# A change to a kernel

A Trainium2 kernel in raw Bass. Each change is traced through the code before it is run; then its result is given, and at the end why.

## The inputs

From the reference program:

~~~python
D_MODEL = 1024
BATCH = 1
SEQ = 256
DEPTH = 2
HEAD_DIM = 64
NSA_HEADS = 8
NSA_GROUPS = 2
NSA_HPG = NSA_HEADS // NSA_GROUPS
CMP_LEN = 32
CMP_STRIDE = 16
CMP_HIDDEN = 256
SEL_BLK = 64
N_SEL = 16
WINDOW = 512
DSA_HEADS = 8
DSA_KV_RANK = 128
IDX_HEADS = 8
IDX_DIM = 64
DSA_TOPK = 256
DIFF_HEADS = 8
DIFF_DIM = 64
D_FF = 4 * D_MODEL
NUM_BUCKETS = 32
MAX_DISTANCE = 128
REL_HEADS = NSA_HEADS + DSA_HEADS
QBLK = 128
N_EVEN = (DEPTH + 1) // 2
N_ODD = DEPTH // 2
ALPHA = (2 * DEPTH) ** 0.25
BETA = (8 * DEPTH) ** -0.25
NEG_INF = -1e30
BIG = 1e9
EPS = 1e-5
NSA_Q = NSA_HEADS * HEAD_DIM
NSA_KV = 2 * NSA_GROUPS * HEAD_DIM
NSA_GATE = NSA_HEADS * 3
DSA_Q = DSA_HEADS * HEAD_DIM
EVEN_SIZES = (NSA_Q, NSA_KV, NSA_KV, NSA_KV, NSA_GATE, DSA_Q, DSA_KV_RANK, IDX_HEADS * IDX_DIM, IDX_DIM, IDX_HEADS)
EVEN_IN = sum(EVEN_SIZES)
EVEN_OUT = NSA_Q + DSA_HEADS * HEAD_DIM
ODD_IN = 3 * DIFF_HEADS * 2 * DIFF_DIM
ODD_OUT = DIFF_HEADS * 2 * DIFF_DIM
DEPTH_2 = 1
CONV_W = 5
def setup_inputs(seed=0):
    out = dict(first_inputs(seed))
    for name, value in second_inputs(seed + 1).items():
        if name != "x":
            out[name + "_2"] = value
    return out
def setup_inputs(seed=0):
    import zlib
    import numpy as np
    out = dict(_drawn_inputs(seed))
    spreads = {}
    factors = {'nsa_pe_k': 19.988,
     'dsa_kv_norm': 8.0,
     'diff_subln': 8.0,
     'dn_out_norm_2': 11.687,
     'q_norm_2': 27.356,
     'k_norm_2': 27.284,
     'norm_mix_post_2': 3.6,
     'norm_mlp_pre_2': 13.642,
     'norm_mlp_post_2': 51.804}
    for name, (base, spread) in spreads.items():
        noise = np.random.default_rng([zlib.crc32(name.encode()), seed]).standard_normal(out[name].shape)
        drawn = base * np.exp(spread * noise) if base else spread * noise
        out[name] = __import__('jax').numpy.asarray(drawn.astype(out[name].dtype))
    for name, factor in factors.items():
        out[name] = (out[name] * factor).astype(out[name].dtype)
    return out
~~~

## The kernel

This version passes the check below. Parts that the changes do not touch are left out, as marked.

~~~python
import math
from contextlib import ExitStack
from functools import partial
import numpy as np
import concourse.bass as bass
from concourse import mybir
F32 = mybir.dt.float32
F32R = mybir.dt.float32r
ALU = mybir.AluOpType
ACT = mybir.ActivationFunctionType
AX_X = mybir.AxisListType.X
ROOTS = "natural_log_exp_and_others"
P = 128
D = 1024
KT = D // P
SEQ = 256
QT = SEQ // P
# ... lines 18 to 27 left out
CMP_LEN, CMP_STRIDE = 32, 16
NCMP = (SEQ - CMP_LEN) // CMP_STRIDE + 1
SCALE = 64 ** -0.5
EXP_MAX = 80.0
HALF = 64
UC = 3 * P
SLOT = 2048
# ... lines 35 to 37 left out
KW = SLOT // D
N_UP = DFF // CW
# ... lines 40 to 43 left out
ALL = slice(0, SEQ)
def tok(t):
    return slice(t * P, (t + 1) * P)
# ... lines 47 to 57 left out
    at = np.where(dist >= 0, t5_bucket(dist), NUM_BUCKETS)
# ... lines 59 to 85 left out
def columns(inputs):
    turn = lambda a: np.asarray(a).reshape(-1, P).T
    return np.ascontiguousarray(np.concatenate([
        np.eye(P, dtype=np.float32), turn(inputs["c"]), turn(inputs["ada_b"]), turn(inputs["ln_g"]),
# ... lines 90 to 92 left out
class Signal:
# ... lines 94 to 99 left out
    def stage(self, name):
# ... lines 101 to 104 left out
    def up(self, *name):
        self.counts[self.on] += 1
        if name:
            self.also(*name)
        return self.sems[self.on], 1
    def also(self, *name):
        here = (self.sems[self.on], self.counts[self.on])
        assert self.counting or self.told[name][1] == here[1], name
        self.told[name] = here
    def at(self, *name):
        return self.told.get(name, (None, 1)) if self.counting else self.told[name]
# ... lines 116 to 122 left out
    def up(self, name):
        if name not in self.sems:
            self.sems[name] = self.ctx.enter_context(self.nc.semaphore(f"in_{name}"))
        self.counts[name] = self.counts.get(name, 0) + 1
        return self.sems[name], 16
    def at(self, name, times=1):
        return self.sems.get(name), 16 * times
class Banks:
# ... lines 131 to 136 left out
    def take(self, e, name, signal, *told, hold=False):
        i = self.free.pop(0)
        if self.emptied[i] is not None:
            of, what = self.emptied[i]
            e.wait_ge(*of.at(*what))
        self.emptied[i] = (signal, told)
        self.by_name[name] = i
        if not hold:
            self.free.append(i)
        return self.t[i]
    def give(self, name):
        self.free.append(self.by_name[name])
    def put_last(self, name):
        self.free.append(self.free.pop(self.free.index(self.by_name[name])))
    def of(self, name):
        return self.t[self.by_name.get(name, 0)]
# ... lines 153 to 157 left out
        self.nc, self.base, self.end = nc, 16512, 229344
        self.at, self.top = 0, 0
    def take(self, name, *shape, rows=P, dtype=F32, at=None):
        n = int(np.prod(shape))
        if at is None:
            at, self.at = self.at, self.at + -(-n // 8) * 8
        assert self.base + 4 * (at + n) <= self.end, (name, at, n, (self.end - self.base) // 4)
        self.top = max(self.top, at + n)
        t = self.nc.alloc_sbuf_tensor_at(name, [P, n], dtype, offset=self.base + 4 * at)
        a = t[0:rows, :]
        if len(shape) == 2:
            return a.rearrange("p (a b) -> p a b", a=shape[0])
        if len(shape) == 3:
            return a.rearrange("p (a b c) -> p a b c", a=shape[0], b=shape[1])
        return a
# ... lines 173 to 181 left out
    for step in range(N_UP + LAG):
# ... lines 183 to 207 left out
    name, layer, kind, at, n = piece
# ... lines 209 to 212 left out
def program(nc, I, out):
    ctx = ExitStack()
    with ctx:
        mem = Memory(nc)
        pe, act, vec, pool = (Signal(nc, ctx, n) for n in ("tensor", "scalar", "vector", "gpsimd"))
        landed = Landed(nc, ctx)
        ps = Banks(nc, ctx)
# ... lines 220 to 256 left out
        bias = mem.take("bias", 16, SEQ)
        ln_at = mem.at
# ... lines 259 to 265 left out
        relu_tmp = mem.take("relu_tmp", 2, 512)
        phase_base = mem.at
        qT = mem.take("qT", 4, SEQ)
        dqT = mem.take("dqT", 4, SEQ)
# ... lines 270 to 276 stand in the diff
        v_sw = mem.take("v_sw", QT, SEQ)
        gates = mem.take("gates", QT, 24)
        ckv = mem.take("ckv", QT, P)
        ckvT = mem.take("ckvT", SEQ)
        iw = mem.take("iw", QT, 8)
        kvn_row = mem.take("kvn_row", P, at=relu_at + 864)
        top8 = mem.take("top8", QT, 8)
        gel = mem.take("gel", 2, 2, 30)
        kcT = mem.take("kcT", 2, NCMP)
        v_cmp = mem.take("v_cmp", 2, HALF)
# ... lines 287 to 293 stand in the diff
        sq = mem.take("sq", QT, P, at=spare_at + 2 * NB * UC)
        bc = mem.take("bc", QT * 8, NCMP, at=spare_at + 2 * NB * UC + 256)
        blk = mem.take("blk", 2, 16, 30, at=spare_at)
        hid = mem.take("hid", 2, SEQ, rows=30, at=spare_at + 960)
# ... lines 298 to 304 stand in the diff
        highs.append(mem.take("high2", SLOT, dtype=F32R, at=phase_base + 4640))
        lows.append(mem.take("low2", SLOT, dtype=F32R, at=phase_base + 4640 + SLOT))
        late_at = phase_base + 160
        LATE = 9
        all_masks = mem.take("masks", 6 * P + (2 * JOIN + 1) * HALF, at=late_at)
        masks = all_masks[:, 0:6 * P].rearrange("p (a b) -> p a b", a=6)
        half_masks = all_masks[:, 6 * P:].rearrange("p (a b) -> p a b", a=2 * JOIN + 1)
        after = late_at + (6 + 2 * LEVELS) * P
# ... lines 313 to 316 left out
        EV, EV_OUT, MLP0 = 0, 8, 12
        OD = MLP0 + 2 * N_UP
        OD_OUT, MLP1 = OD + 12, OD + 16
        IN2 = MLP1 + 2 * N_UP
        OUT2 = IN2 + 11
        MLP2 = OUT2 + 4
        assert len(WEIGHTS) == MLP2 + 2 * N_UP
        PLACE, BEFORE = [], []
        for c in range(len(WEIGHTS)):
            may = range(2 if c < MLP0 or IN2 + 9 <= c < MLP2 else 3)
            held = {i: max([b for b in range(c) if PLACE[b] == i], default=-1) for i in may}
            PLACE.append(min(may, key=lambda i: held[i]))
            BEFORE.append(held[PLACE[c]])
        w = lambda *c: [("w", i) for i in c]
        ada = lambda l, j: [("ada", l, j, 0), ("ada", l, j, 1)]
        raw_ = lambda *name: [("raw", name if len(name) > 1 else name[0])]
        def mlp_loads(base, beside):
            got = w(base, base + 1)
            for step in range(2 * N_UP - 2):
                got += w(base + 2 + step)
# ... lines 337 to 368 left out
        def low_made(c):
            return vec.at("low", c)
# ... lines 371 to 376 left out
        def round_weights(e, c):
            e.wait_ge(*ring_landed(("w", c)))
            if BEFORE[c] >= 0:
                e.wait_ge(*pe.at("used", BEFORE[c]))
            e.activation(weights(c)[0], in_ring(("w", c)), ACT.Copy).then_inc(*act.up("high", c))
        def lower_weights(e, c):
            high, low = weights(c)
            e.wait_ge(*act.at("high", c))
            e.tensor_tensor(low, in_ring(("w", c)), high.bitcast(F32), ALU.subtract).then_inc(*vec.up("low", c))
# ... lines 386 to 390 left out
        def feature_product3(e, w, c0, src, toks, out_):
            for k in range(KT):
                last = split_mm(e, out_, (w[0][:, k, c0:c0 + P], w[1][:, k, c0:c0 + P]),
                                (src[0][:, k, toks], src[1][:, k, toks]), k == 0, k == KT - 1)
            return last
        def token_product3(e, w, n_cols, src, toks, out_):
            for k in range(KT):
                last = split_mm(e, out_, (src[0][:, k, toks], src[1][:, k, toks]),
                                (w[0][:, k, 0:n_cols], w[1][:, k, 0:n_cols]), k == 0, k == KT - 1)
            return last
        def feature_product(e, w, c0, m, src, toks, out_):
            n = w.shape[1]
            for k in range(n):
                last = e.matmul(out_, w[:, k, c0:c0 + m], src[:, k, toks], start=k == 0, stop=k == n - 1)
            return last
        def token_product(e, w, c0, n_cols, src, toks, out_):
            n = w.shape[1]
            for k in range(n):
                last = e.matmul(out_, src[:, k, toks], w[:, k, c0:c0 + n_cols], start=k == 0, stop=k == n - 1)
            return last
        def rsqrt(e, dst, src, scale, eps, *told):
            n = src.shape[0]
            e.activation(dst, src, ACT.Ln, bias=eps[0:n, 0:1], scale=scale).then_inc(*act.up())
# ... lines 414 to 427 left out
        def ada_half(e, l, j, kc):
# ... lines 429 to 431 left out
            if kc == 0 and n >= 2:
                e.wait_ge(*pe.at("ada_sum", n - 2))
# ... lines 434 to 441 left out
        def ada_sum(e, l, j):
            n = ADA_N[l, j]
            acc = ada_acc[:, n % 2, :]
            b = ps.take(e, ("ada", n), vec, "ada_put", n)
            e.wait_ge(*vec.at("ada", l, j, 1))
            if j // 2 in (2, 5):
                m = e.matmul(b[:, :], ones, acc, start=True, stop=True)
            else:
                for i in range(4):
                    m = e.matmul(b[:, i:i + 1], acc[:, i * P:(i + 1) * P], ones[:, 0:1], start=True, stop=True)
            m.then_inc(*pe.up("ada_sum", n))
        def ada_put(e, l, j):
            n, part, half = ADA_N[l, j], j // 2, j % 2
            b = ps.of(("ada", n))
            e.wait_ge(*pe.at("ada_sum", n))
            if part in (2, 5):
                rows = gate_rows[:, part // 3, half_cols(half)]
                e.wait_ge(*landed.at(f"gate{part // 3}", l + 1))
                e.scalar_tensor_tensor(rows, b[:, :], 1.0, rows, ALU.add, ALU.add).then_inc(*vec.up("ada_put", n))
            else:
                which = {0: 0, 1: 1, 3: 2, 4: 3}[part]
                e.tensor_tensor(ada_cols[:, which, half * 4:half * 4 + 4], b[:, 0:4], col("ada_b", l * 48 + j * 4, 4),
                                ALU.add).then_inc(*vec.up("ada_put", n))
# ... lines 465 to 478 left out
            e.tensor_tensor(mod_cols[:, 1, :], mod_cols[:, 0, :], col("ln_b", ln * KT, KT), ALU.mult).then_inc(*vec.up())
# ... lines 480 to 482 left out
            e.tensor_tensor(mod_cols[:, 0, :], mod_cols[:, 0, :], col("ln_g", ln * KT, KT), ALU.mult).then_inc(*vec.up(*told))
        HALVES = (slice(0, HALF), slice(HALF, P))
        PARTS = ((0, slice(0, P)), (1, slice(P, UC)))
        def project(e, c, dst, n=2):
# ... lines 487 to 715 left out
        def ev_vector(e):
# ... lines 717 to 736 left out
            e.wait_ge(*landed.at("xT"))
# ... lines 738 to 747 left out
            e.wait_ge(*landed.at("kvn"))
            for t in range(QT):
                c = e.scalar_tensor_tensor(ckv[:, t, :], ps.of("kv")[:, tok(t)], stats[:, 0, 4 + t:5 + t], kvn_row,
                                           ALU.mult, ALU.mult)
                c.then_inc(*(vec.up("ckv") if t else vec.up()))
# ... lines 753 to 803 left out
            for par in range(2):
                e.wait_ge(*pe.at("cmp", par))
                e.scalar_tensor_tensor(pc[:, par::2, 0:NCMP], ps.of(("cmp", par))[:, 0:SEQ].rearrange("p (a n) -> p a n", n=32)[:, :, 0:NCMP],
                                       SCALE, bc[:, par::2, :], ALU.mult, ALU.add).then_inc(*vec.up("cmp", par))
# ... lines 808 to 812 left out
            e.tensor_tensor(z, z, cst[:, 0, :].unsqueeze(2).broadcast_to([P, QT * 8, NCMP]), ALU.subtract).then_inc(
# ... lines 814 to 824 left out
            e.tensor_tensor(z, z, cst[:, 3, :].unsqueeze(2).broadcast_to([P, QT * 8, NCMP]), ALU.mult).then_inc(
                *vec.up("pc"))
        def compress_gpsimd(e, kv):
            h_, g_ = hid[0:30, 0, :], hid[0:30, 1, :]
            e.wait_ge(*act.at("hidden", kv))
            e.tensor_tensor(g_, h_, h_, ALU.mult).then_inc(*pool.up())
# ... lines 831 to 833 left out
            e.tensor_tensor(g_, g_, h_, ALU.mult).then_inc(*pool.up())
            e.wait_ge(*pool.now())
            e.tensor_scalar(g_, g_, -EXP_MAX / 2, None, ALU.max).then_inc(*pool.up("gelu", kv))
        def ev_gpsimd(e):
            pool.stage("ev")
            e.wait_ge(*vec.at("isc", 7, 1))
            for c in (slice(0, P), slice(2 * P, UC)):
                a = e.affine_select(out=isc[:, c], in_=isc[:, c], compare_op=ALU.is_ge, fill=NEG, base=0,
# ... lines 842 to 846 left out
            e.tensor_scalar(gates, gates, -EXP_MAX, None, ALU.max).then_inc(*pool.up("gates"))
            e.memset(pc, 0.0).then_inc(*pool.up())
            e.wait_ge(*vec.at("ckv"))
# ... lines 850 to 865 stand in the diff
            for mp in range(2):
                e.matmul(ps.of(("unit", u + mp))[:, 0:P], lhs(mp, 0), rhs(mp, tok(0)), start=True, stop=True)
            for mp in range(2):
                m = e.matmul(ps.of(("unit", u + mp))[:, P:UC], lhs(mp, 1), rhs(mp, ALL), start=True, stop=True)
                m.then_inc(*pe.up("logits", u + mp))
        def unit_logits_vector(e, u, scale, bias0, bias1, slot_free):
            z, st, b = z_of(u), st_of(u), ps.of(("unit", u))
            e.wait_ge(*pe.at("logits", u))
            if slot_free:
                e.wait_ge(*slot_free)
            e.scalar_tensor_tensor(z[:, 0:P], b[:, 0:P], scale, bias0, ALU.mult, ALU.add).then_inc(*vec.up("z0", u))
            e.scalar_tensor_tensor(z[:, P:UC], b[:, P:UC], scale, bias1, ALU.mult, ALU.add).then_inc(*vec.up("z", u))
            e.wait_ge(*vec.at("z0", u))
            e.tensor_reduce(st[:, 0:1], z[:, 0:P], AX_X, ALU.max, negate=True).then_inc(*vec.up())
            e.wait_ge(*vec.at("z", u))
            e.tensor_reduce(st[:, 1:2], z[:, P:UC], AX_X, ALU.max, negate=True).then_inc(*vec.up("max", u))
        def unit_logits_scalar(e, u):
            z, st = z_of(u), st_of(u)
            e.wait_ge(*vec.at("max", u))
            for t, c in PARTS:
                x = e.activation(z[:, c], z[:, c], ACT.Exp, bias=st[:, t:t + 1], accum_out=st[:, 2 + t:3 + t])
                x.then_inc(*(act.up("e", u) if t else act.up()))
# ... lines 888 to 893 left out
        def unit_turn_tensor(e, u, by):
            z = z_of(u)
            b = ps.take(e, ("turn", u), act, "pT", u)
            e.wait_ge(*by.at("p", u))
            for i in range(3):
                m = e.transpose(b[:, tok(i)], z[:, tok(i)], ident)
            m.then_inc(*pe.up("turn", u))
        def unit_turn_scalar(e, u, slot_free):
            e.wait_ge(*pe.at("turn", u))
            if slot_free:
                e.wait_ge(*slot_free)
            e.activation(pT_of(u), ps.of(("turn", u))[:, 0:UC], ACT.Copy).then_inc(*act.up("pT", u))
        def head_out_scalar(e, i, name, stage):
            e.wait_ge(*pe.at(*name))
            e.activation(oH[:, i, :], ps.of(name)[:, 0:SEQ], ACT.Copy).then_inc(*act.up("o_high", stage, i))
        def head_out_vector(e, i, name, stage):
            e.wait_ge(*act.at("o_high", stage, i))
            e.tensor_tensor(oL[:, i, :], ps.of(name)[:, 0:SEQ], oH[:, i, :].bitcast(F32), ALU.subtract).then_inc(
                *vec.up("o", stage, i))
        def out_begin(e, tag):
# ... lines 914 to 922 stand in the diff
                                 (w_[0][:, kk, cs], w_[1][:, kk, cs]), first and kk == 0, last and kk == KW - 1)
                    if last and kk == KW - 1 and half == 0:
                        m.then_inc(*pe.up("out_half", tag, t))
            return m
        def out_step(e, tag, c, src, first):
            e.wait_ge(*low_made(c))
            for t in range(QT):
                m = out_multiply(e, tag, c, src, t, first, False)
            m.then_inc(*pe.up("used", c))
        def out_tail(e, tag, cs, srcs, second=None):
            for t in range(QT):
                if t == 0:
                    e.wait_ge(*low_made(cs[0]))
                out_multiply(e, tag, cs[0], srcs[0], t, False, False).then_inc(*pe.up("tail", tag, t))
                if t == QT - 1:
                    pe.also("used", cs[0])
                if t == 0:
                    e.wait_ge(*low_made(cs[1]))
                    if second:
                        e.wait_ge(*second)
                out_multiply(e, tag, cs[1], srcs[1], t, False, True).then_inc(*pe.up("out", tag, t))
            pe.also("used", cs[1])
        heads_of = lambda i: [(oH[:, k, :], oL[:, k, :]) for k in range(KW * i, KW * i + KW)]
        NSA = [(2 * i + r, branch) for i in range(4) for branch in range(2) for r in range(2)]
        DSA0 = len(NSA)
        BRANCH = ((k_sel, 0), (k_win, P))
        SELECTS = {2: ((0, 0), (0, 1)), 4: ((1, 0), (1, 1)), 5: ((2, 0), (2, 1)), 6: ((3, 0), (3, 1))}
        for i in range(8):
# ... lines 951 to 987 stand in the diff
                    project(e, 6, "dq0")
                elif d < 3:
                    if d == 1:
                        e.wait_ge(*low_made(7))
                    b = ps.take(e, ("dq1", d - 1), act, "dq1", d - 1)
                    feature_product3(e, weights(7), (d - 1) * P, x_split, ALL, b[:, 0:SEQ]).then_inc(
# ... lines 994 to 1105 stand in the diff
            e.wait_ge(*vec.at("taken", r - 1, t))
            e.max(top8[:, t, :], taken[:, c]).then_inc(*vec.up("top", r, t))
        def select_replace(e, r, t):
            c = PARTS[t][1]
            e.wait_ge(*vec.at("top", r, t))
            e.match_replace(taken[:, c], top8[:, t, :], taken[:, c], REPLACED).then_inc(*vec.up("taken", r, t))
        def attention_vector(e):
            def coefficient(u):
                if u < 0:
                    return
                st = st_of(u)
                e.wait_ge(*act.at("e", u))
                if u >= DSA0:
                    e.reciprocal(st[:, 4:6], st[:, 2:4]).then_inc(*vec.up("coef", u))
                    return
                h, branch = NSA[u]
                e.reciprocal(st[:, 4:6], st[:, 2:4]).then_inc(*vec.up("sums", u))
                e.wait_ge(*vec.at("sums", u))
                e.tensor_tensor(st[:, 4:6], st[:, 4:6], gates[:, :, 3 * h + 1 + branch], ALU.mult).then_inc(
                    *vec.up("coef", u))
            def mask_bias(h):
                if h < 8:
                    if h >= 2:
                        e.wait_ge(*vec.at("z", DSA0 + h - 2))
                    e.tensor_tensor(dbias[:, h % 2, 0:P], bias[:, 8 + h, P:SEQ], taken[:, 0:P], ALU.add).then_inc(
                        *vec.up("dbias", h))
            def sparse_logits_vector(h):
                e.wait_ge(*vec.at("dbias", h))
# ... lines 1134 to 1142 stand in the diff
                    vec.also("taken", -1, 1)
                rounds = SELECTS.get(u, ())
                for r, t in rounds:
                    select_largest(e, r, t)
                coefficient(u - 1)
                for r, t in rounds:
                    select_replace(e, r, t)
                if u in (1, 3):
                    lower_weights(e, 7 + u // 2)
                if u == 14:
                    for t in range(2):
                        e.wait_ge(*vec.at("taken", 7, t))
# ... lines 1155 to 1184 stand in the diff
            def mask_bias(h):
                e.tensor_tensor(dbias[:, h % 2, P:UC], bias[:, 8 + h, :], taken[:, P:UC], ALU.add).then_inc(
                    *pool.up("dbias", h))
            for u in range(DSA0 + 8):
                if u == 14:
                    e.wait_ge(*vec.at("mask"))
                    mask_bias(0)
                    mask_bias(1)
                h = u - DSA0 + 2
                if 2 <= h < 8:
                    e.wait_ge(*vec.at("z", DSA0 + h - 2))
                    mask_bias(h)
                unit_scale_gpsimd(e, u)
        def features_tensor(e, tag, t, src, by, rows=P, ready=None):
# ... lines 1199 to 1204 left out
        def feature_puts(e, by, tag, t, i, dst, at, scale, shift, rows):
            e.wait_ge(*pe.at("T", tag, t, i))
            for k in range(4):
                kk = 4 * i + k
                src, o = ps.of(("T", tag, t, i))[:, k * P:k * P + rows], dst[:, kk, at:at + rows]
# ... lines 1210 to 1221 left out
        def feature_high(e, by, tag, t, i, dst, halves_, at, rows=P):
# ... lines 1223 to 1225 left out
        def feature_low(e, tag, t, i, dst, halves_, at, rows=P):
# ... lines 1227 to 1241 left out
        def norm_scalar(e, tag, c0):
            g, b = mod_cols[:, 0, :], mod_cols[:, 1, :]
            for t in range(QT):
# ... lines 1245 to 1248 left out
                e.activation(n_tok[:, t, 0:512], y_tmp[:, t, 0:512], ACT.Identity, scale=rstd, bias=shift).then_inc(
# ... lines 1250 to 1294 left out
        def new_residual(e, tag, ln_uses, t):
            x_, n_ = x_tok[:, t, :], n_tok[:, t, :]
            if t == 0:
                e.wait_ge(*landed.at("ln_rows", 2 * ln_uses))
# ... lines 1299 to 1308 left out
        def mlp_tensor(e, tag, base, between, beside={}):
# ... lines 1310 to 1331 left out
            last = (N_UP - 2, N_UP - 1)
            out_tail(e, tag, [down_at(base, i) for i in last], [u_of(i) for i in last])
        def mlp_scalar(e, tag, base, tmp, beside={}):
# ... lines 1335 to 1354 left out
        def mlp_vector(e, tag, base, tmp, between, beside={}):
# ... lines 1356 to 1375 left out
        PAIRS = 3
# ... lines 1377 to 1394 left out
        def diff_tensor(e):
# ... lines 1396 to 1409 left out
            for step in range(STEPS):
# ... lines 1411 to 1422 left out
                if 0 <= h < 8:
# ... lines 1424 to 1427 left out
                    b, p_ = ps.of(("o2", i)), pT_of(u)
                    vh = slice(h % 2 * P, (h % 2 + 1) * P)
                    o, v_ = b[:, h % 2 * SEQ:(h % 2 + 1) * SEQ], lambda t: v2[:, 2 * (i % PAIRS) + t, vh]
# ... lines 1431 to 1579 left out
        mem.at = after_cols
# ... lines 1581 to 1597 left out
        mem.at = two_at
# ... lines 1599 to 1615 left out
        mem.at = phase_base + 4640
# ... lines 1617 to 1630 left out
        mem.at = after_cols
# ... lines 1632 to 1915 left out
        def by_half(b, rows, n, at=0, groups=4):
# ... lines 1917 to 1923 left out
        before = {(0, 0): (0, 2), (0, 1): (0, 0), (1, 1): (1, 2), (1, 0): (1, 1)}
        def delta_tensor(e, d, t, first):
            C, back, cols_, real, v_ = of_chunk(d, t)
# ... lines 1927 to 2037 left out
        def delta_scalar(e, d, t, first):
            C, back, cols_, real, v_ = of_chunk(d, t)
# ... lines 2040 to 2097 left out
        def delta_vector(e, d, t, first):
            C, back, cols_, real, v_ = of_chunk(d, t)
# ... lines 2100 to 2214 left out
        AXIAL = [(pair, t) for pair in range(4) for t in range(QT)]
        def axial_tensor(e):
# ... lines 2217 to 2234 left out
            for step in range(len(AXIAL) + 2):
                u = step - 2
                if u >= 0:
                    pair, t = AXIAL[u]
# ... lines 2239 to 2263 left out
                if u < len(AXIAL):
                    pair, t = AXIAL[u]
# ... lines 2266 to 2273 left out
        def axial_scalar(e):
# ... lines 2275 to 2295 left out
            for step in range(len(AXIAL) + 2):
# ... lines 2297 to 2302 left out
                if 0 <= u < len(AXIAL):
                    if u >= 2:
                        e.wait_ge(*pe.at("avalues", u - 2))
                    for i in range(2):
                        b, p_ = ps.of(("aturn", u, i)), paT[u % 2][:, i, :]
# ... lines 2308 to 2313 left out
                if u < len(AXIAL):
                    pair, t = AXIAL[u]
# ... lines 2316 to 2364 left out
        def axial_vector(e):
# ... lines 2366 to 2368 left out
            for step in range(len(AXIAL) + 2):
# ... lines 2370 to 2378 left out
                if u < len(AXIAL):
                    pair, t = AXIAL[u]
# ... lines 2381 to 2506 left out
        def tensor(e):
# ... lines 2508 to 2510 left out
            norm_tensor(e, "y0")
            pe.stage("mlp0")
            for t in range(QT):
                for i in range(2):
                    e.wait_ge(*vec.at("h", "y0", t, i))
# ... lines 2516 to 2589 left out
        def gpsimd(e):
# ... lines 2591 to 2593 left out
            pool.stage("two")
            in_gpsimd(e)
        def row_loads(e, ln):
            if ln:
                e.wait_ge(*vec.at("x", ("y0", "m0", "y1")[ln - 1], QT - 1))
            else:
                e.wait_ge(*vec.at("o", "dsa", 7))
            for i, name in enumerate(("ln_g", "ln_b")):
                e.dma_start(ln_rows[:, i, :], I[name][ln // 2, ln % 2].partition_broadcast(P)).then_inc(*landed.up("ln_rows"))
        def early_loads(e):
            e.dma_start(hT, I["xT"][:, :, :]).then_inc(*landed.up("xT"))
# ... lines 2605 to 2611 stand in the diff
            for t in range(QT):
                e.dma_start(x_tok[:, t, :], I["x"][0, tok(t), :]).then_inc(*landed.up("x_tok"))
        def late_loads(e):
            e.wait_ge(*pe.at("out", "y1", QT - 1))
            e.dma_start(all_masks, I["square_masks"][:, :]).then_inc(*landed.up("late"))
            e.dma_start(a_log_row, I["a_log_2"][0].rearrange("a b -> (a b)").partition_broadcast(P)).then_inc(*landed.up("late"))
            e.dma_start(dtb_row, I["dt_bias_2"][0].rearrange("a b -> (a b)").partition_broadcast(P)).then_inc(*landed.up("late"))
            e.dma_start(qk_norm_row[:, 0, :], I["q_norm_2"][0].partition_broadcast(P)).then_inc(*landed.up("late"))
            e.dma_start(qk_norm_row[:, 1, :], I["k_norm_2"][0].partition_broadcast(P)).then_inc(*landed.up("late"))
            e.dma_start(meta_x, I["meta_tokens_2"][:, :]).then_inc(*landed.up("late"))
            for t in range(3):
                r = TT_ROWS[t]
                e.dma_start(rope[0:r, t, :], I["rope_tables"][t * P:t * P + r, :]).then_inc(*landed.up("late"))
        def post_mix_load(e):
            for d in range(2):
                e.wait_ge(*pe.at("s", (d, 2)))
            e.dma_start(post_mix, I["norm_mix_post_2"][0].partition_broadcast(P)).then_inc(*landed.up("post"))
        def post_mlp_load(e):
            e.wait_ge(*vec.at("dn", 1))
            e.dma_start(post_mlp, I["norm_mlp_post_2"][0].partition_broadcast(P)).then_inc(*landed.up("post"))
# ... lines 2632 to 2640 left out
        def sync(e):
            e.dma_start(cols_t, I["columns"][:, :]).then_inc(*landed.up("cols"))
            for k, item in enumerate(LOADS):
# ... lines 2644 to 2649 left out
                e.dma_start(ring_part(item), source(item)).then_inc(*landed.up(f"ring{k % SLOTS}"))
            for t in range(QT):
                e.wait_ge(*vec.at("post", "m2", t))
                e.dma_start(out[0, tok(t), :], x_tok[:, t, :]).then_inc(*landed.up("stored"))
            e.wait_ge(*landed.at("stored", QT))
# ... lines 2655 to 2658 left out
        for counts in (pe, act, vec, pool, landed, ps):
            counts.again()
        block = ctx.enter_context(nc.Block())
        block.tensor(tensor)
        block.scalar(scalar)
        block.vector(vector)
# ... lines 2665 to 2671 stand in the diff
    arrays = {n: np.ascontiguousarray(inputs[n]) for n in INPUTS}
# ... lines 2673 to 2680 stand in the diff
        w = packed(inputs, piece)
        arrays["chunks"][i, :, 0:w.shape[1]] = w
    for key, piece in RAW.items():
        arrays[raw_name(key)] = packed(inputs, piece)
    ada = np.asarray(inputs["ada_w"]).reshape(2, 2, 4, P, 12, 512)
    arrays["ada_halves"] = np.ascontiguousarray(ada.transpose(0, 4, 1, 3, 2, 5)).reshape(2, 12, 2, P, SLOT)
    arrays["rope_tables"] = rope_tables()
    return arrays
def kernel(**inputs):
# ... lines 2690 to 2692 left out
    arrays = prepare(inputs)
    aps = {n: nc.dram_tensor(n, a.shape, mybir.dt.from_np(a.dtype), kind="ExternalInput").ap()
           for n, a in arrays.items()}
# ... lines 2696 to 2699 left out
~~~

## The check

Each version is built for the chip and then run in the instruction-level simulator with its race detector on. The run must end, and the outputs must be finite and agree with the reference within bounds. A version can fail by a data race, a semaphore race, a deadlock, NaN or inf, wrong values, a read of memory that it has not written, or a refusal by the build. The simulator fills memory that was never written with NaN and refuses most reads of bytes that still belong to an earlier tile.

## Change 1, to the kernel above

~~~diff
--- before.py
+++ after.py
@@ -270,7 +270,8 @@
         iq_at = mem.at
         iqT = mem.take("iqT", 4, SEQ)
         raw = mem.take("raw", 4, SEQ)
-        qlatT = mem.take("qlatT", 8, SEQ, at=iq_at)
+        kdT = mem.take("kdT", 4, SEQ, at=iq_at)
+        vd = mem.take("vd", QT, 512, at=iq_at + 4 * SEQ)
         k_sel = mem.take("k_sel", 2, SEQ)
         k_win = mem.take("k_win", 2, SEQ)
         ikT = mem.take("ikT", SEQ)
@@ -287,7 +288,7 @@
         pc = mem.take("pc", QT * 8, 32)
         w_uv = mem.take("w_uv", 512)
         pcT = mem.take("pcT", 2, SEQ)
-        ukT = mem.take("ukT", 4, P)
+        w_uk = mem.take("w_uk", 512)
         NB = 4
         zb = mem.take("zb", NB, UC, at=spare_at)
         pT = mem.take("pT", NB, UC, at=spare_at + NB * UC)
@@ -298,7 +299,6 @@
         isc = mem.take("isc", UC, at=ln_at)
         taken = mem.take("taken", UC, at=ln_at + UC)
         relu = mem.take("relu", 2, UC, at=ln_at + 2 * UC)
-        olat = mem.take("olat", 2, SEQ, at=ln_at + 4 * UC)
         cst = mem.take("cst", 4, QT * 8, at=relu_at)
         ust = mem.take("ust", NB, 8, at=relu_at + 64)
         dbias = mem.take("dbias", 2, UC, at=relu_at + 96)
@@ -850,16 +850,12 @@
             e.memset(bc, NEG).then_inc(*pool.up())
             first = (2 * P - 1 - (P + CMP_LEN - 1)) // CMP_STRIDE + 1
             e.wait_ge(*pool.now())
-            e.wait_ge(*landed.at("bias", 2))
+            e.wait_ge(*landed.at("bias"))
             e.tensor_copy(bc[:, 0:8, 0:first], bias[:, 0:8, P + CMP_LEN - 1::CMP_STRIDE]).then_inc(*pool.up())
             e.tensor_copy(bc[:, 8:16, :], bias[:, 0:8, CMP_LEN - 1::CMP_STRIDE][:, :, 0:NCMP]).then_inc(*pool.up("bc"))
         z_of = lambda u: zb[:, u % NB, :]
         pT_of = lambda u: pT[:, u % NB, :]
         st_of = lambda u: ust[:, u % NB, :]
-        def unit_logits_tensor(e, u, lhs, rhs):
-            b = ps.take(e, ("unit", u), vec, "z", u)
-            e.matmul(b[:, 0:P], lhs(0), rhs(tok(0)), start=True, stop=True)
-            e.matmul(b[:, P:UC], lhs(1), rhs(ALL), start=True, stop=True).then_inc(*pe.up("logits", u))
         def pair_logits_tensor(e, u, lhs, rhs):
             for mp in range(2):
                 ps.take(e, ("unit", u + mp), vec, "z", u + mp)
@@ -914,9 +910,10 @@
             for t in range(QT):
                 for half in range(2):
                     ps.take(e, (tag, t, half), vec, "y", tag, t, half, hold=True)
-        def out_multiply(e, tag, c, src, t, first, last):
+        def out_multiply(e, tag, c, src, t, first, last, kks=range(KW)):
             w_ = weights(c)
-            for kk, (h_, l_) in enumerate(src):
+            for kk in kks:
+                h_, l_ = src[kk]
                 for half in range(2):
                     cs = half_cols(half)
                     m = split_mm(e, ps.of((tag, t, half))[:, :], (h_[:, tok(t)], l_[:, tok(t)]),
@@ -951,37 +948,67 @@
             SELECTS[7 + i] = ((4 + i // 2, i % 2),)
         def slot_free(u, signal, name):
             return signal.at(name, u - NB) if u >= NB else None
-        def sparse_logits_tensor(e, h):
-            unit_logits_tensor(e, DSA0 + h, lambda t: qlatT[:, h, tok(t)], lambda c: ckvT[:, c])
+        N_NSA = len(NSA) // 2
+        DOUBLES = N_NSA + 4
         def two_logits_tensor(e, d):
+            if d >= N_NSA:
+                p = d - N_NSA
+                e.wait_ge(*act.at("kd", p // 2))
+                e.wait_ge(*act.at("dq1", 1))
+                pair_logits_tensor(e, 2 * d, lambda r, t: dqT[HALVES[r], p, tok(t)], lambda r, c: kdT[HALVES[r], p, c])
+                return
             h, branch = NSA[2 * d]
             kk = BRANCH[branch][0]
             pair_logits_tensor(e, 2 * d, lambda r, t: qT[HALVES[r], h // 2, tok(t)], lambda r, c: kk[HALVES[r], h // 4, c])
         def two_values_tensor(e, d):
-            h, branch = NSA[2 * d]
-            g, c0, i = h // 4, BRANCH[branch][1], h // 2
-            v_ = lambda t: v_sw[:, t, c0 + g * HALF:c0 + (g + 1) * HALF]
-            if branch == 0:
-                ps.take(e, ("heads", i), vec, "o", "nsa", i, hold=True)
-                if d == 0:
-                    e.wait_ge(*act.at("pcT"))
-                for r in range(2):
-                    base = 32 * ((h + r) % 4)
-                    e.matmul(ps.of(("heads", i))[HALVES[r], 0:SEQ], v_cmp[base:base + NCMP, g, :],
-                             pcT[base:base + NCMP, g, :], start=True, stop=False)
+            if d >= N_NSA:
+                i = d - N_NSA + 4
+                first, last, stage = True, True, "dsa"
+                v_ = lambda r, t: vd[:, t, (2 * (i - 4) + r) * HALF:(2 * (i - 4) + r + 1) * HALF]
+                ps.take(e, ("heads", i), vec, "o", "dsa", i, hold=True)
+                if i == 4:
+                    e.wait_ge(*act.at("vd", 1))
+            else:
+                h, branch = NSA[2 * d]
+                g, c0, i = h // 4, BRANCH[branch][1], h // 2
+                first, last = False, branch == 1
+                v_ = lambda r, t: v_sw[:, t, c0 + g * HALF:c0 + (g + 1) * HALF]
+                if branch == 0:
+                    ps.take(e, ("heads", i), vec, "o", "nsa", i, hold=True)
+                    if d == 0:
+                        e.wait_ge(*act.at("pcT"))
+                    for r in range(2):
+                        base = 32 * ((h + r) % 4)
+                        e.matmul(ps.of(("heads", i))[HALVES[r], 0:SEQ], v_cmp[base:base + NCMP, g, :],
+                                 pcT[base:base + NCMP, g, :], start=True, stop=False)
             b = ps.of(("heads", i))
             for r in range(2):
                 e.wait_ge(*act.at("pT", 2 * d + r))
-                e.matmul(b[HALVES[r], 0:SEQ], v_(0), pT_of(2 * d + r)[:, 0:SEQ], start=False, stop=False)
+                e.matmul(b[HALVES[r], 0:SEQ], v_(r, 0), pT_of(2 * d + r)[:, 0:SEQ], start=first, stop=False)
             for r in range(2):
-                m = e.matmul(b[HALVES[r], P:SEQ], v_(1), pT_of(2 * d + r)[:, SEQ:UC], start=False, stop=branch == 1)
+                m = e.matmul(b[HALVES[r], P:SEQ], v_(r, 1), pT_of(2 * d + r)[:, SEQ:UC], start=False, stop=last)
                 m.then_inc(*pe.up("values", 2 * d + r))
-            if branch:
+            if last:
                 pe.also("heads", i)
                 ps.give(("heads", i))
+        def sparse_keys_tensor(e, j):
+            b = ps.take(e, ("kd", j), act, "kd", j)
+            if j == 0:
+                e.wait_ge(*landed.at("w_uk"))
+                e.wait_ge(*act.at("ckvT"))
+            for i in range(2):
+                p = 2 * j + i
+                m = e.matmul(b[:, i * SEQ:(i + 1) * SEQ], w_uk[:, tok(p)], ckvT, start=True, stop=True)
+            m.then_inc(*pe.up("kd", j))
+        def sparse_values_tensor(e, t):
+            b = ps.take(e, ("vd", t), act, "vd", t)
+            if t == 0:
+                e.wait_ge(*landed.at("w_uv"))
+            e.matmul(b[:, :], ckvT[:, tok(t)], w_uv, start=True, stop=True).then_inc(*pe.up("vd", t))
         def attention_tensor(e):
-            for d in range(8):
-                two_logits_tensor(e, d)
+            for d in range(DOUBLES + 2):
+                if d < DOUBLES:
+                    two_logits_tensor(e, d)
                 if d >= 2:
                     unit_turn_tensor(e, 2 * d - 3, pool)
                 if d == 0:
@@ -994,112 +1021,69 @@
                         *pe.up("product", "dq1", d - 1))
                     if d == 2:
                         pe.also("used", 7)
+                elif d < 5:
+                    sparse_keys_tensor(e, d - 3)
                 elif d < 7:
-                    js = (2 * d - 6, 2 * d - 5)
-                    for j in js:
-                        ps.take(e, ("ql", j), act, "ql", j)
-                    if d == 3:
-                        e.wait_ge(*act.at("dq1", 1))
-                    for j in js:
-                        e.matmul(ps.of(("ql", j))[:, 0:SEQ], ukT[HALVES[j % 2], j // 2, :], dqT[HALVES[j % 2], j // 2, :],
-                                 start=True, stop=True).then_inc(*pe.up("ql", j))
+                    sparse_values_tensor(e, d - 5)
                 if d >= 2:
                     two_values_tensor(e, d - 2)
-                if d >= 1:
+                if 1 <= d <= DOUBLES:
                     unit_turn_tensor(e, 2 * d - 2, pool)
-            e.wait_ge(*act.at("ql", 7))
-            sparse_logits_tensor(e, 0)
-            unit_turn_tensor(e, 13, pool)
-            sparse_logits_tensor(e, 1)
-            two_values_tensor(e, 6)
-            out_begin(e, "y0")
-            e.wait_ge(*vec.at("o", "nsa", 1))
-            out_step(e, "y0", EV_OUT, heads_of(0), True)
-            for r in range(2):
-                unit_turn_tensor(e, 14 + r, pool)
-            for step in range(2, 8 + 4):
-                if step < 8:
-                    sparse_logits_tensor(e, step)
-                if step == 2:
-                    two_values_tensor(e, 7)
-                h = step - 2
-                if 0 <= h < 8:
-                    unit_turn_tensor(e, DSA0 + h, pool)
-                if step == 3:
+                if d == 8:
+                    out_begin(e, "y0")
+                    e.wait_ge(*vec.at("o", "nsa", 1))
+                    e.wait_ge(*low_made(EV_OUT))
+                if 8 <= d < 10:
+                    m = out_multiply(e, "y0", EV_OUT, heads_of(0), d - 8, True, False)
+                    if d == 9:
+                        m.then_inc(*pe.up("used", EV_OUT))
+                        ada_sum(e, 0, 9)
+                if d == 10:
                     e.wait_ge(*vec.at("o", "nsa", 3))
-                    out_step(e, "y0", EV_OUT + 1, heads_of(1), False)
-                h = step - 3
-                if 0 <= h < 8:
-                    b, p_ = ps.take(e, ("olat", h), act, "olat", h), pT_of(DSA0 + h)
-                    e.wait_ge(*act.at("pT", DSA0 + h))
-                    e.matmul(b[:, 0:SEQ], ckv[:, 0, :], p_[:, 0:SEQ], start=True, stop=False)
-                    e.matmul(b[:, P:SEQ], ckv[:, 1, :], p_[:, SEQ:UC], start=False, stop=True).then_inc(
-                        *pe.up("values", DSA0 + h))
-                h = step - 4
-                if h >= 0:
-                    pair = ("heads", 4 + h // 2)
-                    if h % 2 == 0:
-                        ps.take(e, pair, vec, "o", "dsa", 4 + h // 2, hold=True)
-                        if h == 0:
-                            e.wait_ge(*landed.at("w_uv"))
-                    e.wait_ge(*act.at("olat", h))
-                    e.matmul(ps.of(pair)[HALVES[h % 2], 0:SEQ], w_uv[:, h * HALF:(h + 1) * HALF], olat[:, h % 2, :],
-                             start=True, stop=True).then_inc(*pe.up("project", h))
-                    if h % 2:
-                        pe.also(*pair)
-                        ps.give(pair)
-            ada_sum(e, 0, 9)
+                    e.wait_ge(*low_made(EV_OUT + 1))
+                if 10 <= d < 12:
+                    m = out_multiply(e, "y0", EV_OUT + 1, heads_of(1), d - 10, False, False)
+                    if d == 11:
+                        m.then_inc(*pe.up("used", EV_OUT + 1))
             e.wait_ge(*vec.at("o", "dsa", 7))
             out_tail(e, "y0", (EV_OUT + 2, EV_OUT + 3), (heads_of(2), heads_of(3)))
         def attention_scalar(e):
             def turn_copy(u):
                 unit_turn_scalar(e, u, slot_free(u, pe, "values"))
-            for d in range(8):
+            for d in range(DOUBLES + 2):
                 if d >= 2:
                     turn_copy(2 * d - 3)
-                unit_logits_scalar(e, 2 * d)
+                if d < DOUBLES:
+                    unit_logits_scalar(e, 2 * d)
                 if d < 2:
                     round_weights(e, 7 + d)
-                elif 3 <= d < 7:
-                    for j in (2 * d - 6, 2 * d - 5):
-                        e.wait_ge(*pe.at("ql", j))
-                        e.activation(qlatT[:, j, :], ps.of(("ql", j))[:, 0:SEQ], ACT.Copy).then_inc(*act.up("ql", j))
-                if d >= 1:
+                elif 3 <= d < 5:
+                    e.wait_ge(*pe.at("kd", d - 3))
+                    e.activation(kdT[:, 2 * (d - 3):2 * (d - 3) + 2, :],
+                                 ps.of(("kd", d - 3))[:, :].rearrange("p (a b) -> p a b", a=2), ACT.Copy).then_inc(*act.up("kd", d - 3))
+                elif 5 <= d < 7:
+                    e.wait_ge(*pe.at("vd", d - 5))
+                    e.activation(vd[:, d - 5, :], ps.of(("vd", d - 5))[:, :], ACT.Copy).then_inc(*act.up("vd", d - 5))
+                if 1 <= d <= DOUBLES:
                     if d < 3:
                         e.wait_ge(*pe.at("product", "dq1", d - 1))
                         e.activation(dqT[:, d + 1, :], ps.of(("dq1", d - 1))[:, 0:SEQ], ACT.Copy).then_inc(
                             *act.up("dq1", d - 1))
                     turn_copy(2 * d - 2)
-                unit_logits_scalar(e, 2 * d + 1)
+                if d < DOUBLES:
+                    unit_logits_scalar(e, 2 * d + 1)
                 if d == 0:
                     pair_copy(e, dqT, "dq0", 0)
-                if d >= 3 and d % 2:
+                if d == 7:
+                    round_weights(e, EV_OUT + 1)
+                if 3 <= d < 10 and d % 2:
                     head_out_scalar(e, (d - 3) // 2, ("heads", (d - 3) // 2), "nsa")
-            turn_copy(13)
-            unit_logits_scalar(e, DSA0)
-            unit_logits_scalar(e, DSA0 + 1)
-            round_weights(e, EV_OUT + 1)
-            turn_copy(14)
-            turn_copy(15)
-            for step in range(2, 8 + 4):
-                if step == 2:
-                    head_out_scalar(e, 3, ("heads", 3), "nsa")
-                if step < 8:
-                    unit_logits_scalar(e, DSA0 + step)
-                h = step - 2
-                if 0 <= h < 8:
-                    turn_copy(DSA0 + h)
-                if step in (3, 8):
-                    round_weights(e, EV_OUT + 2 + step // 8)
-                h = step - 3
-                if 0 <= h < 8:
-                    e.wait_ge(*pe.at("values", DSA0 + h))
-                    if h >= 2:
-                        e.wait_ge(*pe.at("project", h - 2))
-                    e.activation(olat[:, h % 2, :], ps.of(("olat", h))[:, 0:SEQ], ACT.Copy).then_inc(*act.up("olat", h))
-                h = step - 4
-                if h >= 0 and h % 2:
-                    head_out_scalar(e, 4 + h // 2, ("heads", 4 + h // 2), "dsa")
+                if d >= 10:
+                    head_out_scalar(e, d - 6, ("heads", d - 6), "dsa")
+                if d == 10:
+                    round_weights(e, EV_OUT + 2)
+                if d == 12:
+                    round_weights(e, EV_OUT + 3)
             round_weights(e, MLP0)
         def select_largest(e, r, t):
             c = PARTS[t][1]
@@ -1134,9 +1118,12 @@
                 e.wait_ge(*pool.at("dbias", h))
                 unit_logits_vector(e, DSA0 + h, SCALE, dbias[:, h % 2, 0:P], dbias[:, h % 2, P:UC],
                                    slot_free(DSA0 + h, pe, "turn"))
-            for u in range(len(NSA)):
-                h = NSA[u][0]
-                unit_logits_vector(e, u, SCALE, bias[:, h, P:SEQ], bias[:, h, :], slot_free(u, pe, "turn"))
+            for u in range(DSA0 + 8):
+                if u < DSA0:
+                    h = NSA[u][0]
+                    unit_logits_vector(e, u, SCALE, bias[:, h, P:SEQ], bias[:, h, :], slot_free(u, pe, "turn"))
+                else:
+                    sparse_logits_vector(u - DSA0)
                 if u == 2:
                     e.wait_ge(*pool.at("isc"))
                     e.tensor_copy(taken, isc).then_inc(*vec.up("taken", -1, 0))
@@ -1155,30 +1142,24 @@
                     e.tensor_scalar(taken, taken, -1e38, 1.0, ALU.is_le, ALU.subtract).then_inc(*vec.up("chosen"))
                     e.wait_ge(*vec.at("chosen"))
                     e.tensor_scalar(taken, taken, -NEG, None, ALU.mult).then_inc(*vec.up("mask"))
-                if u % 4 == 3 and u >= 7:
+                if u == 15:
+                    e.wait_ge(*vec.at("mask"))
+                    mask_bias(0)
+                    mask_bias(1)
+                if u >= DSA0:
+                    mask_bias(u - DSA0 + 2)
+                if u % 4 == 3 and 7 <= u < DSA0 + 4:
                     head_out_vector(e, u // 4 - 1, ("heads", u // 4 - 1), "nsa")
-            e.wait_ge(*vec.at("mask"))
-            mask_bias(0)
-            mask_bias(1)
-            for h in range(2):
-                sparse_logits_vector(h)
-                coefficient(DSA0 + h - 1)
-                mask_bias(h + 2)
-            coefficient(DSA0 + 1)
-            lower_weights(e, EV_OUT + 1)
-            for step in range(2, 8 + 4):
-                if step == 2:
-                    head_out_vector(e, 3, ("heads", 3), "nsa")
-                if step < 8:
-                    sparse_logits_vector(step)
-                if 2 < step < 9:
-                    coefficient(DSA0 + step - 1)
-                mask_bias(step + 2)
-                if step in (3, 8):
-                    lower_weights(e, EV_OUT + 2 + step // 8)
-                h = step - 4
-                if h >= 0 and h % 2:
-                    head_out_vector(e, 4 + h // 2, ("heads", 4 + h // 2), "dsa")
+                if u == DSA0:
+                    lower_weights(e, EV_OUT + 1)
+                if u in (21, 23):
+                    head_out_vector(e, 4 + (u - 21) // 2, ("heads", 4 + (u - 21) // 2), "dsa")
+                if u == 22:
+                    lower_weights(e, EV_OUT + 2)
+            coefficient(DSA0 + 7)
+            head_out_vector(e, 6, ("heads", 6), "dsa")
+            lower_weights(e, EV_OUT + 3)
+            head_out_vector(e, 7, ("heads", 7), "dsa")
             ada_put(e, 0, 9)
             lower_weights(e, MLP0)
         def attention_gpsimd(e):
@@ -2605,7 +2586,7 @@
             e.dma_start(kvn_row, I["dsa_kv_norm"][0].partition_broadcast(P)).then_inc(*landed.up("kvn"))
         def mixer_loads(e):
             e.dma_start(bias, I["bias_by_distance"][:, :, :]).then_inc(*landed.up("bias"))
-            e.dma_start(ukT, I["ukT"][:, :, :]).then_inc(*landed.up("bias"))
+            e.dma_start(w_uk, I["dsa_w_uk"][0].rearrange("r h d -> r (h d)")).then_inc(*landed.up("w_uk"))
             e.dma_start(w_uv, I["dsa_w_uv"][0].rearrange("r h d -> r (h d)")).then_inc(*landed.up("w_uv"))
             e.dma_start(lam, I["diff_lam"][0].rearrange("a d -> (a d)").partition_broadcast(P)).then_inc(*landed.up("lam"))
         def residual_load(e):
@@ -2665,7 +2646,7 @@
         block.gpsimd(gpsimd)
         block.sync(sync)
 INPUTS = [
-    "x", "ada_b", "ln_g", "ln_b", "dsa_kv_norm", "dsa_w_uv", "diff_lam", "meta_tokens_2", "a_log_2", "dt_bias_2",
+    "x", "ada_b", "ln_g", "ln_b", "dsa_kv_norm", "dsa_w_uk", "dsa_w_uv", "diff_lam", "meta_tokens_2", "a_log_2", "dt_bias_2",
     "q_norm_2", "k_norm_2", "norm_mix_post_2", "norm_mlp_post_2",
 ]
 def prepare(inputs):
@@ -2673,8 +2654,6 @@
     arrays["columns"] = columns(inputs)
     arrays["bias_by_distance"] = bias_by_distance(np.asarray(inputs["rel_bias"]))
     arrays["xT"] = np.ascontiguousarray(np.asarray(inputs["x"])[0].T.reshape(KT, P, SEQ).transpose(1, 0, 2))
-    uk = np.asarray(inputs["dsa_w_uk"])[0].reshape(P, 4, P)
-    arrays["ukT"] = np.ascontiguousarray(uk.transpose(2, 1, 0))
     arrays["square_masks"] = square_masks()
     arrays["chunks"] = np.zeros((len(WEIGHTS), P, SLOT), np.float32)
     for i, piece in enumerate(WEIGHTS):
~~~

### Trace

1. The diff, hunk by hunk.
- Memory: `kdT` (4×256) and `vd` (2×512) replace `qlatT` (8×256) at `iq_at`. `w_uk` (512) replaces `ukT` (4×128), and `olat` goes.
- `compress`/`bc` part: the wait `landed.at("bias", 2)` becomes `landed.at("bias")`. `unit_logits_tensor` goes.
- `out_multiply`: gains `kks`, default `range(KW)`.
- PE: DSA heads become pairs in `two_logits_tensor` and `two_values_tensor`. There are new `kd` and `vd` products, one loop `for d in range(DOUBLES + 2)` with `DOUBLES` = 12, `out_begin` at d = 8 and `ada_sum(e, 0, 9)` at d = 9.
- ACT: `kdT`/`vd` copies, head copies at d ≥ 10, and moved `round_weights`.
- Vector: one loop over 24 units, with moved head subtractions and weight lows. `ada_put(e, 0, 9)` stays at the end.
- Loads: `w_uk` has its own semaphore, and `INPUTS`/`prepare` match.

2. Space and overlay. 1024 + 1024 = 2048 floats is exactly what `qlatT` covered, and `w_uk` equals `ukT`. Are old readers of `iqT`/`raw` overtaken? ACT writes `kdT` at d = 3 after `pe.at("kd", 0)`, and `vd` at d = 5 and 6. The removed code wrote the same halves at d = 3–4 and d = 5–6. PE readers of `iqT` come before the `kd` matmul in program order, and matmuls complete in order. The readers of `raw` are in lines left out.

3. Loads. `bias` now has one DMA, so its count is 16 and the new wait matches. `w_uk` is waited on by `landed.at("w_uk")` before the first `kd` matmul; `w_uv` by `landed.at("w_uv")` at t = 0 of `sparse_values_tensor`. Whether a left-out line still names `("bias", 2)` is not visible.

4. Arithmetic of the new products.
- `kd`: lhsT `w_uk[:, tok(p)]` is [128 r, 128], rhs `ckvT` is [128 r, 256], and two outputs fill 512 columns, one bank.
- `vd`: lhsT `ckvT[:, tok(t)]` with rhs `w_uv` gives [128 tokens, 512], one bank.
- Logits: both operands use `HALVES[r]`, K = 64, and the two row tiles write two different unit banks.
- Values for r = 0 write partitions 0–63 and for r = 1 write 64–127. `start=first` clears bits only over the quadrants written, as the Trainium skill's PSUM page states, so r = 1 does not undo r = 0. The second part, `start=False`, adds on columns P:SEQ.

The algebra is right.

5. Can PE's bank takes now wait for something that comes later? `Banks.take` pops the front of `free` and waits on that bank's last `emptied` event. A non-held bank is put at the back at once. PSUM has 8 banks per partition, so at most 8 entries exist. The sequence is followed from d = 2, writing U for unit, T for turn, H for heads. After d = 2: `dq1(0), T0, U4, U5, T1, dq1(1), T2`, with H0 held.
- d = 3 takes U6, U7, T3, kd0, gives H0, takes T4. Queue: dq1(1), T2, U6, U7, T3, kd0, H0, T4.
- d = 4: U8, U9, T5, kd1, H1 held, T6. Queue: H0, T4, U8, U9, T5, kd1, T6.
- d = 5: U10 pops H0, needing `("o","nsa",0)`, which Vector does at u = 7, fed by ACT at d = 3. That is satisfied by earlier PE work. After T8 the queue is kd1, T6, U10, U11, T7, vd0, H1, T8.
- d = 6 leaves H1, T8, U12, U13, T9, vd1, T10. d = 7 leaves T9, vd1, T10, U14, U15, T11, H2, T12.

6. d = 8. U16, U17, T13 pop T9, vd1, T10. `two_values_tensor(6)` takes H3, held, on U14; T14 pops U15. `out_begin` then takes four held banks: T11, H2, T12, U16. The H2 bank needs `("o","nsa",2)`, done by Vector at u = 15 from ACT's d = 7 copy. The U16 bank needs `("z",16)`, which depends on the logits just issued, on `dbias` 0 from Vector u = 15 and Pool u = 14, and on turn 12. These all proceed. Five banks are now held, leaving `U17, T13, T14`.

7. d = 9. U18, U19 and T15 pop those three. `two_values_tensor(7)` has branch 1, so `last` is true and H3 is given back. The queue is U18, U19, T15, H3. T16 pops U18. Then `ada_sum(e, 0, 9)` runs `b = ps.take(e, ("ada", n), vec, "ada_put", n)`; it pops U19 and waits for `("z",19)`. Vector reaches that: logits 19 and turn 15 are issued, and `dbias` 3 comes from Pool at u = 17. The queue is T15, H3, T16, ada. The ada bank's release is now Vector's `ada_put`.

8. d = 10. U20 pops T15 and U21 pops H3, whose `("o","nsa",3)` is made at Vector u = 19 from ACT's d = 9 copy. T17 (u = 2·10−3) pops T16. Then `two_values_tensor(8)` has i = 4 and runs `ps.take(e, ("heads", i), vec, "o", "dsa", i, hold=True)`. The front is ada, so PE waits for `("ada_put", n)` before any matmul of heads 4.

9. When does Vector do `ada_put(e, 0, 9)`? The printed place is after `head_out_vector(e, 7, ("heads", 7), "dsa")`, at the very end of `attention_vector`. Before it, at u = 21, Vector executes `head_out_vector(e, 4, ...)`, which waits for `act.at("o_high", "dsa", 4)`. ACT makes that in `head_out_scalar(e, d - 6, ...)` at d = 10, after `e.wait_ge(*pe.at("heads", 4))`. PE raises `("heads", 4)` only through the last matmul of `two_values_tensor(8)`, which sits behind the wait of step 8. The ring PE → Vector → ACT → PE is closed. Vector would also need logits 22 and 23, issued at PE d = 11.

10. Does the ring rest on the starting bank order? No. After H3 is given at most four banks are free, ada is last of them, and the takes U20, U21, T17 leave it in front for H4. With fewer banks an even earlier take would meet it. `put_last` is not called anywhere in the printed attention code. The removed code called `ada_sum` after every head take, so no take of this phase followed it.

11. Remaining places. `round_weights(EV_OUT + 1)` at ACT d = 7 needs `used` 7, from PE d = 2: fine. `round_weights(EV_OUT + 2)` at d = 10 follows the blocked head copy and needs `used` 8 from PE d = 9. `mask_bias` for units 16–23 reads slots released by `("z", …)` waits, as `h >= 2` states. `SELECTS` and its mask at u = 14 do not move. No unordered access was found before d = 10.

12. Weighing. The products, overlays and loads trace clean as far as printed. The recycled ada bank stops PE at d = 10 on every schedule, since each queue is in order and the wait value belongs to a later Vector instruction behind the ring. The forecast is a deadlock with PE waiting on `ada_put`, ACT on `("heads", 4)` and Vector on `o_high` dsa 4.

Verdict before the run: it deadlocks (chance of passing: 4 in 100).

### Result

The version deadlocked.

~~~text
DeadlockException: Deadlock detected!
simulate(): machine quiescent with 12 timeline(s) still parked — deadlock:
  Core 0: DVE waits for ACT, ACT waits for PE, PE waits for DVE.
  Core 0: DVE is stuck at I-10898 (TensorTensor, kernel.py:907): scalar_ev (Sem107) is 147 and must be >= 151. ACT I-8560 (Activation, kernel.py:901) would add 1, but comes 1 instruction after I-8559, where ACT is stuck; 41 more instructions would add to it.
  Core 0: ACT is stuck at I-8559 (EventSemaphore, just before kernel.py:901): tensor_ev (Sem100) is 113 and must be >= 116. PE I-1141 (Matmult, kernel.py:989) would add 1, but comes 3 instructions after I-1137, where PE is stuck; 28 more instructions would add to it.
  Core 0: PE is stuck at I-1137 (EventSemaphore, just before kernel.py:987): vector_ev (Sem114) is 330 and must be >= 348. DVE I-10898 (TensorTensor, kernel.py:907
~~~

## Trying a fix

Steps 8 and 9 found this ring: PE's missing 348 is `ada_put`, eighteen increments past 330. DVE's 151 is `o_high` dsa 4. ACT's 116 is turn 18, three past 113, so ACT parks just before the `heads` 4 copy. `ada_sum` belongs after every head take.

~~~diff
--- before.py
+++ after.py
@@ -1038,5 +1038,4 @@
                     if d == 9:
                         m.then_inc(*pe.up("used", EV_OUT))
-                        ada_sum(e, 0, 9)
                 if d == 10:
                     e.wait_ge(*vec.at("o", "nsa", 3))
@@ -1046,4 +1045,5 @@
                     if d == 11:
                         m.then_inc(*pe.up("used", EV_OUT + 1))
+            ada_sum(e, 0, 9)
             e.wait_ge(*vec.at("o", "dsa", 7))
             out_tail(e, "y0", (EV_OUT + 2, EV_OUT + 3), (heads_of(2), heads_of(3)))
~~~

Heads 4 now takes T16's bank, released by ACT. Followed to d = 13, the takes wait only on earlier events; the free order ends H6, T22, T23, H7. `ada_sum` then pops H6, whose subtraction precedes `ada_put` on Vector. No count or space total changes. The remaining risk is a wrong value, or a race behind the old stop or in left-out lines; it looks small. Chance of passing: 87 in 100.

The patched version passed the check.

The run confirms that moving `ada_sum(e, 0, 9)` behind the loop removes the ring, and that nothing it hid fails the check; the patched version was not run on a chip. The patch cures the fault but gives up the product's place at `d == 9`. "Belongs after every head take" is too strong: `ada_put` at `u == 20`, untested, would also break the ring. "Just before" skips `unit_logits_scalar(e, 2 * d + 1)`.

## Why change 1 failed

The deciding rule is in `Banks.take`: a recycled bank waits for its last reader, so that reader may not stand behind work that needs the bank's next taker or anything queued after it on the taker's engine. Before the change, the place of `ada_sum` after the loop protected the late `ada_put`. A chip would hang too: the Trainium skill's page on debugging hangs names unsatisfiable semaphore waits as a cause (not run).

The trace in hindsight. The forecast was right, and steps 7 to 9 decided it. Step 12 is false in "ACT on ("heads", 4)": ACT stands earlier in `d == 10`, in `turn_copy(2 * d - 2)`. Step 11 is false in "reads slots": `mask_bias` writes the `dbias` slots that the `z` waits release. Step 9's ring closes either way, since the head copy comes after that wait. Step 2 leaned on left-out readers of `raw`, and step 3 left a doubt about `("bias", 2)`; the patched version keeps those lines and passed.

To carry over. When the order of bank takes changes, follow the free list from each moved take to that bank's next taker. Check that its release on the other engine does not come after work which needs that taker or anything queued behind it.
